# Two-layer trunk: attention plus gated linear recurrence, then grouped top-two mixture-of-experts

A Trainium2 kernel in Tile, and a series of changes to it. Each change is traced through the code, then its result is given.

Each of the two layers streams its mixer weights through slots of the SBUF tile `A`, splits them into high and low float32r parts, and computes attention, the gated recurrence and the output projection before a layer norm. A router then picks two of 32 experts per token, and the expert loop works on 32 gathered tokens at a time. Gate and up weights rotate through four `guslot` buffers and down weights through three `dslot` buffers, while matmul outputs pass through four PSUM slots of tag `misc` and accumulate in `yacc`. Experts with more than 32 tokens take further rounds in `overflow`, under a `tc.If` at the head of each trip. Tile orders engines by tracked accesses and slot releases, and `pin` keeps chosen instructions in program order.

## The inputs

The reference program's inputs, by name, type and shape:

~~~text
x: float32 [1, 256, 1024]
w_in: float32 [2, 1024, 5632]
w_sink: float32 [2, 8]
w_conv: float32 [2, 4, 1024]
b_conv: float32 [2, 1024]
w_rec_gate: float32 [2, 2, 8, 128, 128]
b_rec_gate: float32 [2, 2, 1024]
w_in_gate: float32 [2, 2, 8, 128, 128]
b_in_gate: float32 [2, 2, 1024]
lru_lambda: float32 [2, 2, 1024]
w_attn_o: float32 [2, 1024, 1024]
w_rnn_o: float32 [2, 1024, 1024]
w_out: float32 [2, 1024, 1024]
ln_g: float32 [2, 2, 1024]
ln_b: float32 [2, 2, 1024]
w_router_group: float32 [2, 1024, 4]
b_router_group: float32 [2, 4]
w_router_expert: float32 [2, 1024, 32]
b_router_expert: float32 [2, 32]
w_exp_gate: float32 [2, 32, 1024, 512]
w_exp_up: float32 [2, 32, 1024, 512]
w_exp_down: float32 [2, 32, 512, 1024]
~~~

## The kernel

This version passes the check below. Parts that the changes do not touch are left out, as marked.

~~~python
import math
from contextlib import ExitStack
import numpy as np
import concourse.bass as bass
import concourse.tile as tile
from concourse import mybir
from concourse._compat import with_exitstack
F32 = mybir.dt.float32
F32R = mybir.dt.float32r
BF16 = mybir.dt.bfloat16
I32 = mybir.dt.int32
AF = mybir.ActivationFunctionType
OP = mybir.AluOpType
AX = mybir.AxisListType
ET = mybir.EngineType
PSUM = bass.MemoryType.PSUM
P = 128
DEPTH = 2
D = 1024
T = 256
KC = D // P
HD = 128
NH = 8
NKV = 2
NE = 32
NG = 4
NR = 64
EPG = 8
FE = 512
FC = FE // P
CAP = 32
ALPHA = (2 * DEPTH) ** 0.25
LN_EPS = 1e-5
LRU_C = 8.0
SCALE = HD ** -0.5
NEG = -1e30
ITEMS = (["k", "v", "q0", "q1", "xr0", "yr0", "q2", "q3", "xr1", "yr1", "xr2", "yr2", "xr3", "yr3"]
         + [f"g{w}{j}" for j in range(4) for w in "ar"] + [f"ao{j}" for j in range(4)]
         + ["rn0", "rn1", "out0", "rn2", "out1", "rn3", "out2", "out3"])
NI = len(ITEMS)
POS = {n: i for i, n in enumerate(ITEMS)}
IW = 2048
NSLOT = 5
GW = 1024
AW = 12288
PIECE = 4096
NHL = 3
SCRATCH = 1024
PIPE = 8
# ... lines 50 to 62 left out
HI_DVE = range(8, 48, 2)
C_ID, C_COS, C_SIN, C_IOTA, C_D32, C_D4, C_AID, C_FOLD, C_BIT = 0, 128, 384, 640, 768, 800, 804, 932, 968
NC32 = 1000
HALF = NE // 2
B_ID, B_MASK, B_U, B_ONE = 0, 128, 640, 768
NCBF = 769
S_CONV, S_CB, S_BR, S_BI, S_LAM = 0, 32, 40, 56, 72
NSM = 88
class Lane:
    def __init__(self):
        self.now = 0.0
        self.live = []
    def add(self, gen, delay=0.0):
        self.live.append([self.now + delay, gen])
    def run(self, gen_due=None):
        progress = True
        while progress:
            progress = False
            for it in sorted(self.live, key=lambda t: t[0]):
                if it[0] <= self.now:
                    try:
                        it[0] = self.now + next(it[1])
                    except StopIteration:
                        self.live.remove(it)
                    progress = True
    def flush(self, gen=None):
        while any(gen is None or it[1] is gen for it in self.live):
            self.now = max(self.now, min(it[0] for it in self.live))
            self.run()
@with_exitstack
def trunk(ctx: ExitStack, tc: tile.TileContext, x_in, mixw, gatew, small, sink, lngb, rw, rb, wg, wu, wd,
# ... lines 94 to 96 left out
    const = ctx.enter_context(tc.tile_pool(name="const", bufs=1, side="left"))
    arena = ctx.enter_context(tc.tile_pool(name="arena", bufs=1, side="left", reuse_waits="tile"))
    x = const.tile([P, 2, D], F32, name="x")
    C = const.tile([P, NC32], F32, name="C")
    B = const.tile([P, NCBF], BF16, name="B")
    A = arena.tile([P, AW], F32, name="A")
    E = arena.tile([P, PIECE], F32, name="E")
    warm = const.tile([P, 4], F32, name="warm")
    ve.memset(warm, 1.0)
    sc.activation(warm[:, 1:2], warm[:, 0:1], AF.Tanh)
    epst = const.tile([P, 1], F32, name="epst")
# ... lines 108 to 124 left out
    sm = const.tile([P, NSM], F32, name="sm")
    sk = const.tile([P, NH], F32, name="sk")
    rwt = const.tile([P, KC, NR], F32, name="rw")
    rbt = const.tile([P, 1], F32, name="rb")
    lnc = const.tile([P, 2, KC], F32, name="lnc")
    def load_small(l):
        sp.dma_start(sm, small[l])
        sp.dma_start(sk, sink[l:l + 1, :].broadcast_to([P, NH]))
        sp.dma_start(rwt, rw[l].rearrange("(p k) n -> p k n", p=P))
        sp.dma_start(rbt, rb[l:l + 1, :].rearrange("o n -> n o"))
        sp.dma_start(lnc, lngb[l, 0].rearrange("j (p k) -> p j k", p=P))
    def pin(ins):
        return tc.keep_in_program_order(ins)
    def table(f):
        return pin(sc.activation(warm[:, 1:2], warm[:, 0:1], f))
    def keep_warm(ps, n, w=512):
        for _ in range(n):
            pin(pe.matmul(ps, identb, B[:, B_MASK:B_MASK + w], start=True, stop=True))
    spx = const.tile([P, 2, 16], F32, name="spx")
    hbx = const.tile([P, 32], F32, name="hbx")
    tmp = const.tile([P, 4, 16], F32, name="sptmp")
    nsk = const.tile([P, NH], F32, name="nsk")
    def prep(ps):
        for k in range(KC):
            pe.matmul(ps, rwt[:, k, :], lnc[:, 1, k:k + 1], start=(k == 0), stop=(k == KC - 1))
        ve.tensor_tensor(rbt[0:NR], rbt[0:NR], ps, OP.add)
        ve.tensor_tensor(rwt, rwt, lnc[:, 0, :, None].broadcast_to([P, KC, NR]), OP.mult)
        lam = sm[:, S_LAM:S_LAM + 16]
        ve.tensor_scalar(nsk[:, :], sk, -1.0, None, OP.mult)
        ve.tensor_scalar(hbx[:, :], sm[:, S_BR:S_BR + 32], 0.5, None, OP.mult)
        e, z, z2, r = (tmp[:, i, :] for i in range(4))
        ve.scalar_tensor_tensor(e, lam, -1.0, lam, OP.mult, OP.min)
        sc.activation(e, e, AF.Exp)
        ve.tensor_scalar(z, e, 2.0, None, OP.add)
        ve.reciprocal(z, z)
        ve.tensor_tensor(z, z, e, OP.mult)
        ve.tensor_tensor(z2, z, z, OP.mult)
        ve.tensor_scalar(r, z2, 1.0 / 15.0, 1.0 / 13.0, OP.mult, OP.add)
        for c in (1.0 / 11.0, 1.0 / 9.0, 1.0 / 7.0, 1.0 / 5.0, 1.0 / 3.0, 1.0):
            ve.tensor_tensor(r, r, z2, OP.mult)
            ve.tensor_scalar(r, r, c, None, OP.add)
        ve.scalar_tensor_tensor(r, z, 2.0, r, OP.mult, OP.mult)
        ve.tensor_scalar(z, lam, -1.0, 0.0, OP.mult, OP.max)
        ve.tensor_tensor(r, r, z, OP.add)
        ve.tensor_scalar(spx[:, 0, :], r, -LRU_C / 2, None, OP.mult)
        ve.tensor_scalar(spx[:, 1, :], r, LRU_C / 2, None, OP.mult)
    def aslot(i):
        return (i + 1) % NSLOT * IW
    def load_item(l, i, cs=slice(0, IW)):
        return sp.dma_start(A[:, aslot(i) + cs.start:aslot(i) + cs.stop], mixw[l, i][:, cs])
    def gslot(p):
        o = NSLOT * IW + (p % 2) * GW
        return A[:, o:o + GW]
    def load_gates(l, p):
        sp.dma_start(gslot(p), gatew[l, p])
    def halves(a):
        return [lambda j=j: a[:, 2 * j:2 * j + 2, :] for j in range(2)]
    def ln_stats(parts):
        st = const.tile([P, 2, 6], F32, tag="lnst", name="lnst", bufs=2)
        mv = const.tile([P, 5], F32, tag="lnmv", name="lnmv", bufs=2)
        for j in range(2):
            pin(ve.bn_stats(st[:, j, :], parts[j]()))
        pin(ve.bn_aggr(mv[:, 0:2], st))
        pin(sc.activation(mv[:, 2:3], mv[:, 1:2], AF.Sqrt, bias=epst))
        return mv
    def ln_r(mv):
        pin(ve.reciprocal(mv[:, 3:4], mv[:, 2:3]))
        pin(ve.scalar_tensor_tensor(mv[:, 4:5], mv[:, 0:1], -1.0, mv[:, 3:4], OP.mult, OP.mult))
    def ln_h(h, mv, dst):
        pin(sc.activation(dst, x[:, h, :], AF.Identity, bias=mv[:, 4:5], scale=mv[:, 3:4]))
    lns = const.tile([P, 4], F32, name="lns")
    def layer_norm(acc, gb, done):
        j4 = lambda a: a.rearrange("p (j c) -> p j c", j=4)
        def ln_a(h, mean, op):
            pin(ve.scalar_tensor_tensor(j4(x[:, h, :]), acc[h], mean, j4(gb[:, 0, :]), op, OP.mult))
        def ln_b(h, r, c0, c1):
            cs = slice(c0, c1)
            pin(ve.scalar_tensor_tensor(x[:, h, cs], x[:, h, cs], r, gb[:, 1, cs], OP.mult, OP.add))
            done(h, cs)
        total, nmean, dev, r = (lns[:, i:i + 1] for i in range(4))
        pin(sc.activation(j4(x[:, 1, :]), acc[1], AF.Copy, accum_out=total))
# ... lines 206 to 216 left out
    for b in range(2):
        load_item(0, 0, slice(b * 1024, b * 1024 + 1024))
    sp.dma_start(C[:, C_COS:], c32[:, C_COS:])
    sp.dma_start(B, cbf)
    load_item(0, 1)
    load_small(0)
# ... lines 223 to 225 left out
    for l in range(DEPTH):
        m0s, m1s, m2s, bs, es = (ExitStack() for _ in range(5))
        m0 = m0s.enter_context(tc.tile_pool(name=f"m0_{l}", bufs=1, side="right", reuse_waits="tile"))
        zps = m0s.enter_context(tc.tile_pool(name=f"zps{l}", bufs=4, space=PSUM, side="left", reuse_waits="tile"))
        m1 = m1s.enter_context(tc.tile_pool(name=f"m1_{l}", bufs=1, side="left", reuse_waits="tile"))
        X = arena.tile([P, 2 * PIECE], F32R, tag="X", name="xr")
        H = arena.tile([P, PIECE], F32R, tag="H", name="hr")
# ... lines 233 to 236 left out
        kT = m1.tile([P, NKV, T], F32, name="kT")
        vt = m1.tile([P, 2, NKV * HD], F32, name="vt")
        qT = m1.tile([P, NH, T], F32, name="qT")
        L = Lane()
        def hilo(hi, lo, src):
            sc.copy(hi, src)
            ve.tensor_tensor(lo, src, hi.bitcast(F32), OP.subtract)
        def zt():
            return zps.tile([P, 2, T], F32, tag="z", name="z")
        def bigt():
            return bigp[0].tile([P, 1024], F32, tag="big", name="big")
# ... lines 248 to 250 left out
        def split(later=False):
# ... lines 252 to 259 left out
            h_ = m0.tile([P, 1024], F32R, tag="wh", name="wh", bufs=NHL)
            l_ = m0.tile([P, 1024], F32R, tag="wl", name="wl", bufs=NHL)
            hi_ = (ve.tensor_copy if i in HI_DVE else sc.copy)(h_, src)
            if later:
                pin(hi_)
            hl[i] = (h_, l_)
            def low():
                lo_ = ve.tensor_tensor(l_, src, h_.bitcast(F32), OP.subtract)
                if later:
                    pin(lo_)
                if b == 1:
                    if it + NSLOT < NI:
                        load_item(l, it + NSLOT)
                    if it in (NI - 4, NI - 2):
                        load_gu0(int(it == NI - 2), wu if it == NI - 2 else wg)
                    if it == NI - 1:
                        load_d(0)
            return low if later else low()
        def zblock(i, z, mh, ml):
            b = blocks[i][1]
            h_, l_ = hl.pop(i)
            hv = h_.rearrange("p (k n) -> p k n", k=KC)
            lv = l_.rearrange("p (k n) -> p k n", k=KC)
            trio = ((hv, mh), (lv, mh), (hv, ml))
            todo = [(k, *t) for t in trio for k in range(KC)] if not i else [(k, *t) for k in range(KC) for t in trio]
            for c, (k, w, m) in enumerate(todo):
                pe.matmul(z[:, b, :], w[:, k, :], m[:, k, :], start=(c == 0), stop=(c == len(todo) - 1))
            L.now += 2.6
        def rope(dst, z):
            t1 = m1.tile([P, 2, T], F32, tag="rt", name="rt", bufs=1)
            ve.tensor_tensor(dst, z, cosT[:, None, :].broadcast_to([P, 2, T]), OP.mult)
            for a, b in ((0, 64), (64, 0)):
                ve.tensor_tensor(t1[a:a + 64], z[b:b + 64], sinT[b:b + 64, None, :].broadcast_to([64, 2, T]), OP.mult)
            ve.tensor_tensor(dst, dst, t1, OP.add)
        def vblock(i, zs):
            b = blocks[i][1]
            h_, l_ = hl.pop(i)
            for h in range(2):
                for k in range(4):
                    ts_, ws = slice(h * P, (h + 1) * P), slice(k * 256, (k + 1) * 256)
                    for c, (m, w) in enumerate(((xh, h_), (xl, h_), (xh, l_))):
                        pe.matmul(zs[h][:, 0, :], m[:, 4 * b + k, ts_], w[:, ws], start=(b + k + c == 0),
                                  stop=(b == 1 and k == 3 and c == 2))
            L.now += 2.6
        def attend(g, qt):
            S = bigt().rearrange("p (h k) -> p h k", h=4)
            for j in range(4):
                pe.matmul(S[:, j, :], qT[:, 4 * g + j, qt * P:(qt + 1) * P], kT[:, g, :], start=True, stop=False)
                ks = slice(P - qt * P, 2 * P - qt * P)
                pe.matmul(S[:, j, ks], identb, maskb[:, qt, ks], start=False, stop=True)
            L.now += 2.2
            yield 2.0
            st = m1.tile([P, 4, 4], F32, tag="ast", name="ast", bufs=2)
            pr = m1.tile([P, 4, T], F32, tag="pr", name="pr", bufs=1)
# ... lines 314 to 327 left out
            for c in range(2):
                for j in range(4):
                    pe.transpose(pt[:, c, j, :], pr[:, j, c * P:(c + 1) * P], ident)
            L.now += 0.9
            yield 1.0
            pts = m1.tile([P, 2, 4, P], F32, tag="pts", name="pts", bufs=1)
            sc.copy(pts, pt)
            yield 4.0
            o = zps.tile([P, 4, P], F32, tag="z", name="ao")
# ... lines 337 to 342 left out
        def attend2(g):
            for qt in range(2):
                yield from attend(g, qt)
                yield 0.0
        def conv(cp, z):
            xc = m1.tile([P, 2, T], F32, tag="xc", name="xc", bufs=2)
            for b in range(2):
                cb = 2 * cp + b
                cw = [sm[:, S_CONV + 8 * t + cb:S_CONV + 8 * t + cb + 1] for t in range(4)]
                sc.activation(xc[:, b, :], z[:, b, :], AF.Identity, bias=sm[:, S_CB + cb:S_CB + cb + 1], scale=cw[2])
                ve.scalar_tensor_tensor(xc[:, b, 2:T], z[:, b, 0:T - 2], cw[0], xc[:, b, 2:T], OP.mult, OP.add)
                ve.scalar_tensor_tensor(xc[:, b, 1:T], z[:, b, 0:T - 1], cw[1], xc[:, b, 1:T], OP.mult, OP.add)
                ve.scalar_tensor_tensor(xc[:, b, 0:T - 1], z[:, b, 1:T], cw[3], xc[:, b, 0:T - 1], OP.mult, OP.add)
            return xc
        def rnn(cp, xc, yz):
            gy = m1.tile([P, 2, T], F32, tag="gy", name="gy", bufs=2)
            sc.activation(gy, yz, AF.Gelu_apprx_tanh)
            gw = gslot(cp).rearrange("p (k d b n) -> p k d b n", k=2, d=2, b=2)
            tr = m1.tile([P, 2, 2, T], F32, tag="tr", name="tr", bufs=2)
            ti = m1.tile([P, 2, 2, T], F32, tag="ti", name="ti", bufs=2)
            for b in range(2):
                cb = 2 * cp + b
                G = bigt().rearrange("p (k d t) -> p k d t", k=2, d=2)
                for kd in range(2):
                    for d in range(2):
                        pe.matmul(G[:, kd, d, :], gw[:, kd, d, b, :], xc[:, b, :], start=True, stop=True)
                L.now += 1.75
                if b == 1 and cp + 2 < 4:
# ... lines 371 to 379 left out
            th = m1.tile([P, 2, 2, T], F32, tag="th", name="th", bufs=1)
            a2 = m1.tile([P, 2, 2, T], F32, tag="a2", name="a2", bufs=1)
# ... lines 382 to 388 left out
            for b in range(2):
                ve.scalar_tensor_tensor(ti[:, b], ti[:, b], 1.0, xc[:, b:b + 1, :].broadcast_to([P, 2, T]), OP.add, OP.mult)
            yield 2.6
            ve.scalar_tensor_tensor(a2, a2, 1.0, th, OP.add, OP.mult)
# ... lines 393 to 404 left out
            rdone.add(cp)
        rdone = set()
        ms = {}
        def load_gu0(i, w):
            pin(sp.dma_start(A[:, i * PIECE:(i + 1) * PIECE], w[l, 0].rearrange("(p k) f -> p (k f)", p=P)))
        guslot = [A[:, 0:2 * PIECE], None, None, None]
        dslot = [A[:, 2 * PIECE:3 * PIECE], E, None]
        def load_gu(e):
            s = guslot[e % 4]
            for i, w in ((0, wg), (1, wu)):
                pin(sp.dma_start(s[:, i * PIECE:(i + 1) * PIECE], w[l, e].rearrange("(p k) f -> p (k f)", p=P)))
        def load_d(e):
            parts = 2 if e == NE - 1 else 1
            w = PIECE // parts
            for i in range(parts):
                cs = slice(i * w, i * w + w)
                pin(sp.dma_start(dslot[e % 3][:, cs], wd[l, e].rearrange("(p c) n -> p (c n)", p=P)[:, cs]))
        lows = []
        warm_ps = zps.tile([P, 512], F32, tag="z", name="scr")
        if not l:
            for _ in range(NW9[2]):
                pin(pe.matmul(warm_ps[:, 0:P], ident, ident, start=True, stop=True))
        else:
            table(AF.Sqrt)
            lows.append(split(True))
            keep_warm(warm_ps, NW7)
            layer_norm(acc, gb, lambda h, cs: None)
            ys.close()
            lows += [split(True) for _ in range(NHL - 2)]
        ys = ExitStack()
        bigp = [m1s.enter_context(tc.tile_pool(name=f"big{l}", bufs=2, space=PSUM, side="right", reuse_waits="tile"))]
        xlo = []
        for h in range(2):
            big = bigp[0].tile([P, 2, 4, P], F32, tag="big", name="xtp")
            for k4 in range(2):
                ps = big[:, k4]
                for j in range(4):
                    k = 4 * k4 + j
                    pin(pe.transpose(ps[:, j, :], x[:, h, k * P:(k + 1) * P], ident))
                hi, lo = (t[:, 4 * k4:4 * k4 + 4, h * P:(h + 1) * P] for t in (xh, xl))
                xlo.append((hi, lo, ps))
            if l and not h:
                keep_warm(warm_ps, NW8)
            if not l:
                for _ in range(NW9[h]):
                    pin(pe.matmul(warm_ps[:, 0:P], ident, ident, start=True, stop=True))
        for c, (hi, lo, ps) in enumerate(xlo):
            if c == 3 and l:
                lows.pop(0)()
            pin((ve.tensor_copy if c == 3 else sc.copy)(hi, ps))
            if not l:
                pin(ve.tensor_tensor(lo, ps, hi.bitcast(F32), OP.subtract))
        for hi, lo, ps in xlo if l else ():
            pin(ve.tensor_tensor(lo, ps, hi.bitcast(F32), OP.subtract))
        for f in lows:
            f()
# ... lines 461 to 464 left out
        if l:
            load_item(l, 4)
        load_d(1)
        acc = gb = m2 = None
        at_gens, rn_gens = [], []
        zcur = None
        for i, (n, b) in enumerate(blocks):
            kind = n.rstrip("0123")
            j = int(n[-1]) if n[-1].isdigit() else 0
            if kind in ("xr", "yr") and j >= 2:
                while j - 2 not in rdone:
                    L.flush(rn_gens[j - 2])
            if n == "ao0" and b == 0:
                L.flush()
                m1s.close()
                ops = m2s.enter_context(tc.tile_pool(name=f"ops{l}", bufs=1, space=PSUM, side="right", reuse_waits="tile"))
                bp = bs.enter_context(tc.tile_pool(name=f"bp{l}", bufs=1, side="left", reuse_waits="tile"))
                guslot[1] = bp.tile([P, 2 * PIECE], F32, name="gu1")
                load_gu(1)
                m2 = m2s.enter_context(tc.tile_pool(name=f"m2_{l}", bufs=1, side="left", reuse_waits="tile"))
                gb = m2.tile([P, 2, D], F32, name="gb1")
                sp.dma_start(gb, lngb[l, 0:1].broadcast_to([P, 2, D]))
                acc = [[ops.tile([P, 512], F32, name=f"acc{h}{q}") for q in range(2)] for h in range(2)]
            if kind == "out":
                mh, ml = ms[j][2:]
                todo = [(b, h, q) for h in range(2) for q in range(2)]
                if n == "out3":
                    todo = [(bb, h, q) for h in range(2) for q in range(2) for bb in range(2)] if b else []
                for bb, h, q in todo:
                    h_, l_ = hl[i - b + bb]
# ... lines 495 to 499 left out
            elif kind == "v":
                if b == 0:
                    zcur = [zt(), zt()]
                vblock(i, zcur)
            else:
                if b == 0:
                    zcur = zt()
# ... lines 507 to 509 left out
            if b == 1:
                if n == "ao3":
                    guslot[2] = arena.tile([P, 2 * PIECE], F32, tag="X", name="gu2")
                    load_gu(2)
            if not l and n == "k" and b == 1:
                prep(zps.tile([P, 512], F32, tag="z", name="ps")[0:NR, 0:1])
            if b == 1:
# ... lines 517 to 519 left out
                elif kind == "v":
                    for h in range(2):
                        sc.copy(vt[:, h, :], z[h][:, 0, :])
                elif kind == "q":
                    rope(qT[:, 2 * j:2 * j + 2, :], z)
# ... lines 525 to 532 left out
                elif kind == "ga":
                    sga = m0.tile([P, 2, T], F32, tag="sga", name="sga", bufs=4)
                    sc.activation(sga, z, AF.Tanh, scale=0.5)
                    ms[j] = [sga]
                elif kind == "gr":
                    sgr = m0.tile([P, 2, T], F32, tag="sgr", name="sgr", bufs=4)
# ... lines 539 to 542 left out
                elif kind == "rn":
# ... lines 544 to 546 left out
                    mh = m2.tile([P, 2, T], F32R, tag="mh", name="mh", bufs=2)
                    ml = m2.tile([P, 2, T], F32R, tag="ml", name="ml", bufs=2)
# ... lines 549 to 554 left out
        ep = es.enter_context(tc.tile_pool(name=f"ep{l}", bufs=1, side="right", reuse_waits="tile"))
        eps = es.enter_context(tc.tile_pool(name=f"eps{l}", bufs=4, space=PSUM, side="left", reuse_waits="tile"))
        guslot[3] = ep.tile([P, 2 * PIECE], F32, name="gu3")
        load_gu(3)
        def misc():
            return eps.tile([P, 512], F32, tag="misc", name="misc")
        dslot[2] = H = arena.tile([P, PIECE], F32, tag="H", name="hf")
# ... lines 562 to 566 left out
        def flip(h):
            for k4 in range(2):
                ps = misc()
                for j in range(4):
                    pin(pe.transpose(ps[:, j * P:(j + 1) * P], xn[:, h, 4 * k4 + j::KC], ident))
                o, i_ = xT[:, h, 4 * k4:4 * k4 + 4, :], ps.rearrange("p (j t) -> p j t", j=4)
                pin((ve.tensor_copy if k4 else sc.copy)(o, i_))
        lt = ep.tile([P, 2, P], F32, name="lt")
        neg, one = ep.tile([P, NG], F32, name="neg"), ep.tile([P, NE], F32, name="one")
        pin(ve.memset(neg, NEG))
        pin(ve.memset(one, 1.0))
        def logits(h):
            keep_warm(scr, NW2[h])
            ps = misc()[:, 0:P]
            for k in range(KC):
                o = k % 2 * NR
                pin(pe.matmul(ps[o:o + NR], rwt[:, k, :], xT[:, h, k, :], start=(k < 2), stop=(k >= KC - 2),
                              tile_position=(0, o)))
            pin(ve.tensor_scalar(lt[:, h, :], ps, rbt, None, OP.add))
        def logits_fold(h):
            pin(pe.matmul(lg[:, h, :], lt[:, h, :], fold, start=True, stop=True))
        def residual(h, q):
            v = x[:, h, q * 512:(q + 1) * 512]
            pin(ve.scalar_tensor_tensor(v, v, ALPHA, acc[h][q], OP.mult, OP.add))
            return v
# ... lines 592 to 599 left out
        for h in range(2):
            gp.tensor_tensor(x[:, h, :], xn[:, h], gb[:, 0, :], OP.mult)
            if h:
                flip(1)
            gp.tensor_tensor(x[:, h, :], x[:, h, :], gb[:, 1, :], OP.add)
        logits_fold(0)
        logits(1)
        logits_fold(1)
        load_d(2)
        m2s.close()
        yps_ = ys.enter_context(tc.tile_pool(name=f"yacc{l}", bufs=1, space=PSUM, side="right", reuse_waits="tile"))
        et = es.enter_context(tc.tile_pool(name=f"et{l}", bufs=1, side="right", reuse_waits="tile"))
        yacc = yps_.tile([P, 4, 2, 256], F32, name="yacc")
        acc = [yacc[:, :, h, :] for h in range(2)]
        def acc_init(h):
            for j in range(4):
                pin(pe.matmul(yacc[:, j, h, :], aident, x[:, h, j * 256:(j + 1) * 256], start=(h == 0), stop=False))
        acc_init(0)
        keep_warm(scr, NW3)
        acc_init(1)
        keep_warm(scr, NW14)
        table(AF.Exp)
        W, R = (ep.tile([P, 2, NE], F32, name=n) for n in ("W", "R"))
        g4, ge, el, oh0, oh1, ab, sc_ = ([ep.tile([P, n], t, name=f"{nm}{h}") for h in range(2)] for nm, n, t in (
            ("g4", NG, F32), ("ge", NG, F32), ("el", NE, F32), ("oh0", NE, F32), ("oh1", NE, F32), ("ab", NE, BF16),
            ("rs", 4, F32)))
        gm, m1_, m2_, t0, t1, t2 = ([ep.tile([P, 1], F32, name=f"{nm}{h}") for h in range(2)]
                                    for nm in ("gm", "mx1", "mx2", "t0", "t1", "t2"))
        def pick(h):
# ... lines 629 to 632 left out
            yield lambda: ve.scalar_tensor_tensor(g4[h], g4[h], t0[h], neg, OP.is_lt, OP.mult)
            yield lambda: ve.tensor_tensor(el[h].rearrange("p (g e) -> p g e", g=NG),
                                   lg[:, h, NG:].rearrange("p (g e) -> p g e", g=NG),
                                   g4[h][:, :, None].broadcast_to([P, NG, EPG]), OP.add)
            yield lambda: ve.tensor_reduce(m1_[h], el[h], AX.X, OP.max)
            yield lambda: ve.scalar_tensor_tensor(oh0[h], el[h], m1_[h], d32, OP.is_equal, OP.mult)
            yield lambda: ve.tensor_reduce(t1[h], oh0[h], AX.X, OP.max)
            yield lambda: ve.scalar_tensor_tensor(oh0[h], oh0[h], t1[h], one, OP.is_equal, OP.mult)
            yield lambda: ve.scalar_tensor_tensor(el[h], oh0[h], 2.0 * NEG, el[h], OP.mult, OP.add)
            yield lambda: ve.tensor_reduce(m2_[h], el[h], AX.X, OP.max)
            yield lambda: ve.scalar_tensor_tensor(oh1[h], el[h], m2_[h], d32, OP.is_equal, OP.mult)
            yield lambda: ve.tensor_reduce(t2[h], oh1[h], AX.X, OP.max)
            yield lambda: ve.scalar_tensor_tensor(ab[h], oh1[h], t2[h], oh0[h], OP.is_equal, OP.add)
# ... lines 646 to 648 left out
        rp = misc()[:, 0:96].rearrange("p (h n) -> p h n", h=3)
        pe.matmul(rp[:, 0, :], upper, ab[0], start=True, stop=True)
        pe.matmul(rp[:, 1, :], onesb, ab[0], start=True, stop=False)
        pe.matmul(rp[:, 1, :], upper, ab[1], start=False, stop=True)
        pe.matmul(rp[:, 2, :], onesb, ab[0], start=True, stop=False)
        pe.matmul(rp[:, 2, :], onesb, ab[1], start=False, stop=True)
        for h in range(2):
            ve.scalar_tensor_tensor(ge[h], lg[:, h, 0:NG], gm[h], one[:, 0:NG], OP.subtract, OP.mult)
            ve.tensor_tensor(sc_[h][:, 0:1], m2_[h], m1_[h], OP.subtract)
            sc.activation(ge[h], ge[h], AF.Exp)
            sc.activation(sc_[h][:, 0:1], sc_[h][:, 0:1], AF.Exp)
        for h in range(2):
            pin(ve.scalar_tensor_tensor(R[:, h], rp[:, h, :], 1.0, ab[h], OP.add, OP.mult))
        mask = et.tile([1, 2], I32, name="mask")
        count = et.tile([1, NE], I32, name="count")
        fl = et.tile([1, NE], F32, name="fl")
        mf = et.tile([1, 2], F32, name="mf")
        def flags():
            n = rp[0:1, 2, :]
            pin(ve.scalar_tensor_tensor(fl, n, CAP + 0.5, bits, OP.is_gt, OP.mult))
            pin(ve.tensor_reduce(mf, fl.rearrange("p (h n) -> p h n", h=2), AX.X, OP.add))
            pin(ve.tensor_copy(mask, mf))
            pin(ve.tensor_copy(count, n))
        def router_rest():
            for h in range(2):
                dm, gv, w1, w2 = (sc_[h][:, i:i + 1] for i in range(4))
                pin(ve.tensor_reduce(gv, ge[h], AX.X, OP.add))
                pin(ve.scalar_tensor_tensor(w1, dm, 1.0, gv, OP.add, OP.mult))
                pin(ve.reciprocal(w1, w1))
                pin(ve.tensor_tensor(w2, w1, dm, OP.mult))
                pin(ve.tensor_scalar(oh1[h], oh1[h], t2[h], w2, OP.is_equal, OP.mult))
                pin(ve.scalar_tensor_tensor(W[:, h], oh0[h], w1, oh1[h], OP.mult, OP.add))
        def onehot(r, t=""):
            oh = et.tile([P, 2, CAP], F32, tag="oh" + t, name="oh", bufs=1 if t else 2)
            for h in range(2):
                pin(ve.tensor_scalar(oh[:, h], iota4[:, 0:CAP], r[h], None, OP.is_equal))
            return oh
        def ranks(e):
            return [R[:, h, e:e + 1] for h in range(2)]
        keep_warm(scr, NW4)
        last = {}
        def gather(oh, t=""):
            ps = misc()
            for h in range(2):
                for j in range(4):
                    last["pe"] = pe.matmul(ps[32 * j:32 * j + 32, 0:2 * P], oh[:, h], x[:, h, j * 256:(j + 1) * 256],
                                           start=(h == 0), stop=(h == 1), tile_position=(0, 32 * j))
            xg = et.tile([P, KC, CAP], F32, tag="xg" + t, name="xg", bufs=1)
            last["ve"] = pin(ve.transpose(xg, ps[:, 0:2 * P].rearrange("p (m k) -> p k m", k=KC)))
            return xg
        def spread(r, e, t=""):
            pws = et.tile([P, 2, P], F32, tag="pws" + t, name="pws", bufs=1)
            pw = et.tile([P, T], F32, tag="pw" + t, name="pw", bufs=1)
            tp = misc()
            for h in range(2):
                ve.tensor_scalar(pws[:, h], iota4, r[h], W[:, h, e:e + 1], OP.is_equal, OP.mult)
                last["pe"] = pe.transpose(tp[:, h * P:(h + 1) * P], pws[:, h], ident)
            last["ve"] = ve.tensor_copy(pw, tp[:, 0:T])
            return pw
        def views(e):
            return (guslot[e % 4].rearrange("p (w k f) -> p w k f", w=2, k=KC),
                    dslot[e % 3].rearrange("p (c n) -> p c n", c=FC))
        def expert_gu(e, xg, then=None):
            Wgu, Wd = views(e)
            gu = misc()
            for k in range(KC):
                for j in range(4):
                    ins = pe.matmul(gu[32 * j:32 * j + 32, 0:2 * P], xg[:, k, :],
                              Wgu[:, :, k, j * P:(j + 1) * P], start=(k == 0), stop=(k == KC - 1),
                              tile_position=(0, 32 * j))
                    if then and not k and not j:
                        then(e, ins)
            return gu
        def expert_mid(gu, t="", hp=None):
            sg = et.tile([P, P], F32, tag="sg" + t[:1], name="esg", bufs=1)
            sc.activation(sg, gu[:, 0:P], AF.Silu)
            ve.tensor_tensor(sg, sg, gu[:, P:2 * P], OP.mult)
            if hp is None:
                hp = et.tile([P, FC, CAP], F32, tag="hp" + t, name="hp", bufs=1)
            last["ve"] = ve.transpose(hp, sg.rearrange("p (m c) -> p c m", c=FC))
            return hp
        def expert_down(e, hp, t=""):
            Wgu, Wd = views(e)
            yp = misc()
            for c in range(FC):
                for j in range(4):
                    last["pe"] = pe.matmul(yp[32 * j:32 * j + 32, 0:256], hp[:, c, :],
                                           Wd[:, c, j * 256:(j + 1) * 256], start=(c == 0), stop=(c == FC - 1),
                                           tile_position=(0, 32 * j))
            y = et.tile([P, 256], F32, tag="y" + t, name="y", bufs=1)
            last["sc"] = sc.copy(y[:, 0:P], yp[:, 0:P])
            last["ve"] = ve.tensor_copy(y[:, P:], yp[:, P:256])
            return y
        def combine(pw, y, last, then=None):
            for r in range(2):
                for j in range(4):
                    h, g = r, slice(32 * j, 32 * j + 32)
                    ins = pe.matmul(yacc[:, j, h, :], pw[g, h * P:(h + 1) * P], y[g, :], start=False, stop=last and r == 1,
                                    tile_position=(32 * j, 0))
                    if then:
                        then(ins)
                        then = None
        def after_all():
            st = ExitStack()
            for n in last:
                st.enter_context(tc.issue_after(last[n].ins))
            return st
        def hint(e, ins):
            with tc.issue_after(ins.ins):
                tc.mark_branch_hint_location(f"over{l}_{e}", hint="LikelyTaken", engines=[ET.PE])
        def beyond(e, b, n):
            rb = et.tile([P, 2], F32, tag=f"rb{n}", name="rb", bufs=1)
            ve.tensor_scalar(rb, R[:, :, e], -float(CAP * b), None, OP.add)
            r = [rb[:, h:h + 1] for h in range(2)]
            return r, onehot(r, f"o{n}")
        def extra_up(e, oho, n):
            return expert_mid(expert_gu(e, gather(oho, "o")), f"o{n}")
        def extra_down(e, r, hp):
            po = spread(r, e, "o")
            combine(po, expert_down(e, hp, "o"), False)
        def overflow(e, release):
# ... lines 770 to 774 left out
            def more(b):
                if b * CAP < T:
                    with tc.If(n > b * CAP):
                        r, oho = beyond(e, b, 3)
                        extra_down(e, r, extra_up(e, oho, 3))
                        more(b + 1)
            h2 = et.tile([P, FC, CAP], F32, tag="hpo2", name="hp", bufs=1)
# ... lines 782 to 784 left out
            release()
            extra_down(e, r1, h1)
            with tc.If(n > 2 * CAP):
                extra_down(e, r2, h2)
        gb = A[:, 0:2 * D].rearrange("p (j d) -> p j d", j=2)
        GB = et.tile([16, P], F32, name="GB")
        gbw = et.tile([P, 2 * D], F32, name="gbw")
        def bcast_gb(i):
            ps = misc()
            for r in range(4 * i, 4 * i + 4):
                pe.matmul(ps[:, r % 4 * P:(r % 4 + 1) * P], ident[0:16, r:r + 1].broadcast_to([16, P]), GB,
                          start=True, stop=True)
            sc.copy(gbw[:, i * 512:(i + 1) * 512], ps)
        oh = onehot(ranks(0))
        flags()
        xg = gather(oh)
        oh = onehot(ranks(1))
        router_rest()
        table(AF.Silu)
# ... lines 804 to 809 left out
        for e in range(NE):
            with tc.If((masks[e // HALF] >> (e % HALF)) & 1, preferred_fallthrough_block=True, label=f"over{l}_{e}") as arm:
                overflow(e, lambda: e + 4 < NE and load_gu(e + 4))
            if e + 4 < NE:
                with arm.Else():
                    load_gu(e + 4)
            ahead = (lambda ins, e=e: hint(e + 1, ins)) if e + 1 < NE else None
            table(AF.Silu)
            hp = expert_mid(gu)
            if e:
                combine(pw, y, False, ahead)
                ahead = None
            if e + 1 < NE:
                xg = gather(oh)
                if ahead:
                    ahead(last["pe"])
            if e + 2 < NE:
                oh = onehot(ranks(e + 2))
            pw = spread(ranks(e), e)
            if e == 4 and l + 1 < DEPTH:
                prep(misc()[0:NR, 0:1])
            y = expert_down(e, hp)
            if e + 3 < NE:
                load_d(e + 3)
            if e == 8:
                pin(sp.dma_start(GB, lngb[l, 1].rearrange("j (q d) -> (j q) d", d=P)))
            if e in range(NE - 12, NE - 8):
                bcast_gb(e - NE + 12)
            if e == NE - 4:
                for j in range(2):
                    sc.copy(gb[:, j, :], gbw[:, j * D:(j + 1) * D])
                for i in range(3 if l + 1 < DEPTH else 0):
                    pin(load_item(l + 1, i))
            if e == NE - 2 and l + 1 < DEPTH:
                pin(load_item(l + 1, 3))
            if e + 1 < NE:
                gu = expert_gu(e + 1, xg)
        combine(pw, y, True)
        es.close()
        bs.close()
    table(AF.Sqrt)
    layer_norm(acc, gb, lambda h, cs: sp.dma_start(out[h * P:(h + 1) * P, cs], x[:, h, cs]))
    ys.close()
def _consts():
# ... lines 854 to 860 left out
    c[:, C_IOTA:C_IOTA + P] = np.arange(P) % CAP + 1
    c[:, C_D32:C_D32 + NE] = NE - np.arange(NE)
    c[:, C_D4:C_D4 + NG] = NG - np.arange(NG)
    c[:, C_AID:C_AID + P] = np.eye(P) * np.float32(ALPHA)
    c[:, C_BIT:C_BIT + NE] = 2.0 ** (np.arange(NE) % HALF)
    for o in (0, NR):
        c[o:o + NG + NE, C_FOLD:C_FOLD + NG + NE] = np.eye(NG + NE)
    b = np.zeros((P, NCBF), np.float32)
    b[:, B_ID:B_ID + P] = np.eye(P)
# ... lines 870 to 875 left out
def _layout(a):
# ... lines 877 to 879 left out
    for n, w, cnt in (("q", 256, 4), ("k", 256, 1), ("v", 256, 1), ("xr", 256, 4), ("yr", 256, 4), ("ga", 256, 4), ("gr", 256, 4)):
        for j in range(cnt):
            cols[n + (str(j) if cnt > 1 else "")] = off
            off += w
    mw = np.empty((DEPTH, NI, P, IW), np.float32)
    def colblock(w, o):
        return w[:, o:o + 256].reshape(KC, P, 2, P).transpose(1, 2, 0, 3).reshape(P, IW)
    for l in range(DEPTH):
        for i, n in enumerate(ITEMS):
# ... lines 889 to 894 left out
            elif n[:2] == "rn":
                mw[l, i] = colblock(a["w_rnn_o"][l], 256 * int(n[2]))
            else:
                j = int(n[3])
                mw[l, i] = a["w_out"][l][256 * j:256 * j + 256].reshape(2, P, D).transpose(1, 0, 2).reshape(P, IW)
    gw = np.stack([a["w_rec_gate"], a["w_in_gate"]], 1).reshape(DEPTH, 2, 2, 4, 2, P, P)
    gw = gw.transpose(0, 3, 5, 1, 2, 4, 6).reshape(DEPTH, 4, P, GW)
    def chan(v):
        return v.reshape(DEPTH, -1, P).transpose(0, 2, 1)
# ... lines 904 to 906 left out
    rw = np.zeros((DEPTH, D, NR), np.float32)
    rw[:, :, 0:NG], rw[:, :, NG:NG + NE] = a["w_router_group"], a["w_router_expert"]
    rb = np.zeros((DEPTH, P), np.float32)
    rb[:, 0:NG], rb[:, NG:NG + NE] = a["b_router_group"], a["b_router_expert"]
    c32, cbf = _consts()
    return [a["x"].reshape(T, D), mw, gw, small, a["w_sink"], lngb, rw, rb, a["w_exp_gate"], a["w_exp_up"],
            a["w_exp_down"], c32, cbf]
def kernel(**inputs):
# ... lines 915 to 919 left out
    for i, v in enumerate(_layout(a)):
        v = np.ascontiguousarray(v)
        arrays[f"in_{i}_dram"] = v
        args.append(nc.dram_tensor(f"in_{i}_dram", v.shape, mybir.dt.from_np(v.dtype), kind="ExternalInput").ap())
    args.append(nc.dram_tensor("out_0_dram", (T, D), F32, kind="ExternalOutput").ap())
# ... lines 925 to 929 left out
~~~

## The check

Each version is built for the chip and then run in the instruction-level simulator with its race detector on. The run must end, and the outputs must be finite and agree with the reference within bounds. A version can fail by a data race (a PSUM bank conflict among them), a semaphore race, a deadlock, NaN or inf, wrong values, a read of memory that it has not written, or a refusal by the build. The simulator fills memory that was never written with NaN and refuses most reads of bytes that still belong to an earlier tile. Tile gives a tile its slot at its first write; tiles of one tag take their slots in the order in which the code first writes them, while other ready work may be reordered; a deadlock over slots is found when the kernel is built.

## Change 1, to the kernel above

~~~diff
--- before.py
+++ after.py
@@ -408,7 +408,7 @@
         def load_gu0(i, w):
             pin(sp.dma_start(A[:, i * PIECE:(i + 1) * PIECE], w[l, 0].rearrange("(p k) f -> p (k f)", p=P)))
         guslot = [A[:, 0:2 * PIECE], None, None, None]
-        dslot = [A[:, 2 * PIECE:3 * PIECE], E, None]
+        dslot = [A[:, 2 * PIECE:3 * PIECE], E, None, None]
         def load_gu(e):
             s = guslot[e % 4]
             for i, w in ((0, wg), (1, wu)):
@@ -418,7 +418,7 @@
             w = PIECE // parts
             for i in range(parts):
                 cs = slice(i * w, i * w + w)
-                pin(sp.dma_start(dslot[e % 3][:, cs], wd[l, e].rearrange("(p c) n -> p (c n)", p=P)[:, cs]))
+                pin(sp.dma_start(dslot[e % 4][:, cs], wd[l, e].rearrange("(p c) n -> p (c n)", p=P)[:, cs]))
         lows = []
         warm_ps = zps.tile([P, 512], F32, tag="z", name="scr")
         if not l:
@@ -571,7 +571,7 @@
                     pin(pe.transpose(ps[:, j * P:(j + 1) * P], xn[:, h, 4 * k4 + j::KC], ident))
                 o, i_ = xT[:, h, 4 * k4:4 * k4 + 4, :], ps.rearrange("p (j t) -> p j t", j=4)
                 pin((ve.tensor_copy if k4 else sc.copy)(o, i_))
-        lt = ep.tile([P, 2, P], F32, name="lt")
+        lt = m2.tile([P, 2, P], F32, name="lt")
         neg, one = ep.tile([P, NG], F32, name="neg"), ep.tile([P, NE], F32, name="one")
         pin(ve.memset(neg, NEG))
         pin(ve.memset(one, 1.0))
@@ -609,6 +609,7 @@
         m2s.close()
         yps_ = ys.enter_context(tc.tile_pool(name=f"yacc{l}", bufs=1, space=PSUM, side="right", reuse_waits="tile"))
         et = es.enter_context(tc.tile_pool(name=f"et{l}", bufs=1, side="right", reuse_waits="tile"))
+        dslot[3] = et.tile([P, PIECE], F32, name="d3")
         yacc = yps_.tile([P, 4, 2, 256], F32, name="yacc")
         acc = [yacc[:, :, h, :] for h in range(2)]
         def acc_init(h):
@@ -618,6 +619,7 @@
         keep_warm(scr, NW3)
         acc_init(1)
         keep_warm(scr, NW14)
+        load_d(3)
         table(AF.Exp)
         W, R = (ep.tile([P, 2, NE], F32, name=n) for n in ("W", "R"))
         g4, ge, el, oh0, oh1, ab, sc_ = ([ep.tile([P, n], t, name=f"{nm}{h}") for h in range(2)] for nm, n, t in (
@@ -686,6 +688,8 @@
         def ranks(e):
             return [R[:, h, e:e + 1] for h in range(2)]
         keep_warm(scr, NW4)
+        pws = et.tile([P, 2, P], F32, name="pws")
+        sg = et.tile([P, P], F32, name="esg")
         last = {}
         def gather(oh, t=""):
             ps = misc()
@@ -697,7 +701,6 @@
             last["ve"] = pin(ve.transpose(xg, ps[:, 0:2 * P].rearrange("p (m k) -> p k m", k=KC)))
             return xg
         def spread(r, e, t=""):
-            pws = et.tile([P, 2, P], F32, tag="pws" + t, name="pws", bufs=1)
             pw = et.tile([P, T], F32, tag="pw" + t, name="pw", bufs=1)
             tp = misc()
             for h in range(2):
@@ -707,7 +710,7 @@
             return pw
         def views(e):
             return (guslot[e % 4].rearrange("p (w k f) -> p w k f", w=2, k=KC),
-                    dslot[e % 3].rearrange("p (c n) -> p c n", c=FC))
+                    dslot[e % 4].rearrange("p (c n) -> p c n", c=FC))
         def expert_gu(e, xg, then=None):
             Wgu, Wd = views(e)
             gu = misc()
@@ -720,7 +723,6 @@
                         then(e, ins)
             return gu
         def expert_mid(gu, t="", hp=None):
-            sg = et.tile([P, P], F32, tag="sg" + t[:1], name="esg", bufs=1)
             sc.activation(sg, gu[:, 0:P], AF.Silu)
             ve.tensor_tensor(sg, sg, gu[:, P:2 * P], OP.mult)
             if hp is None:
@@ -788,13 +790,12 @@
                 extra_down(e, r2, h2)
         gb = A[:, 0:2 * D].rearrange("p (j d) -> p j d", j=2)
         GB = et.tile([16, P], F32, name="GB")
-        gbw = et.tile([P, 2 * D], F32, name="gbw")
         def bcast_gb(i):
             ps = misc()
             for r in range(4 * i, 4 * i + 4):
-                pe.matmul(ps[:, r % 4 * P:(r % 4 + 1) * P], ident[0:16, r:r + 1].broadcast_to([16, P]), GB,
-                          start=True, stop=True)
-            sc.copy(gbw[:, i * 512:(i + 1) * 512], ps)
+                pin(pe.matmul(ps[:, r % 4 * P:(r % 4 + 1) * P], ident[0:16, r:r + 1].broadcast_to([16, P]), GB,
+                          start=True, stop=True))
+            pin(sc.copy(gb[:, i // 2, i % 2 * 512:(i % 2 + 1) * 512], ps))
         oh = onehot(ranks(0))
         flags()
         xg = gather(oh)
@@ -829,15 +830,14 @@
             if e == 4 and l + 1 < DEPTH:
                 prep(misc()[0:NR, 0:1])
             y = expert_down(e, hp)
-            if e + 3 < NE:
-                load_d(e + 3)
+            if e + 4 < NE:
+                load_d(e + 4)
             if e == 8:
                 pin(sp.dma_start(GB, lngb[l, 1].rearrange("j (q d) -> (j q) d", d=P)))
-            if e in range(NE - 12, NE - 8):
-                bcast_gb(e - NE + 12)
+            if NE - 4 <= e < NE - 2:
+                for i in range(2):
+                    bcast_gb(2 * (e - NE + 4) + i)
             if e == NE - 4:
-                for j in range(2):
-                    sc.copy(gb[:, j, :], gbw[:, j * D:(j + 1) * D])
                 for i in range(3 if l + 1 < DEPTH else 0):
                     pin(load_item(l + 1, i))
             if e == NE - 2 and l + 1 < DEPTH:
~~~

The change adds a fourth down-weight buffer `d3`, moves `lt` to `m2`, makes `pws` and `sg` single tiles shared by main and overflow paths, and drops `gbw` so `bcast_gb` writes `gb` directly. Two things are to be checked: whether `pws` and `sg`, first written inside `overflow`'s `tc.If`, are validly held for every later use, and whether `bcast_gb` writes `gb` only after `guslot[0]`'s last read.

`sg = et.tile([P, P], F32, name="esg")` is now one tile, written in code order first by `expert_mid` of an overflow round inside the `tc.If`, then by the main `hp = expert_mid(gu)` after it. Both write the same bytes, so the main `sc.activation(sg, gu[:, 0:P], AF.Silu)` must follow the block. An overflow round calls `misc()` in `gather`, `expert_gu`, `spread` and `expert_down`: four tiles for the four slots of `eps`. The `tc.If` is scheduled as one unit, so it starts only with four slots free.

In the first trip `gu` holds one slot, leaving three. Only the main activation and `ve.tensor_tensor(sg, sg, gu[:, P:2 * P], OP.mult)` release `gu`. They wait for the block through `sg`, and the block waits for the slot of `gu`. The circle closes at the first `tc.If`. `pws` merely makes the main `spread` wait as well.

`gb` lies in `guslot[0]`, whose last expert is 28; `bcast_gb` is called in trips 28 and 29, behind those reads. The deadlock is over `misc`.

Verdict: it deadlocks.

Result: the version deadlocked.

~~~text
DeadlockException: Deadlock detected!
Tile misc_2868 (needed by I-2846, BassTileConditionalBlock from kernel.py::812) is waiting for a slot of tag 'misc' (without tag= or offset=, a tile's tag is its name) of pool 'eps0' (bufs=4); only 1 of that tag's slots is held (by misc_2779), but this control-flow block can't start until as many are free as its body uses.
If the tiles on a line above must be live at the same time, raise bufs= for their tag or give some of them another tag.
  line 925, in kernel: with tile.TileContext(nc) as tc:
~~~

## Change 2, to the kernel above

~~~diff
--- before.py
+++ after.py
@@ -408,7 +408,7 @@
         def load_gu0(i, w):
             pin(sp.dma_start(A[:, i * PIECE:(i + 1) * PIECE], w[l, 0].rearrange("(p k) f -> p (k f)", p=P)))
         guslot = [A[:, 0:2 * PIECE], None, None, None]
-        dslot = [A[:, 2 * PIECE:3 * PIECE], E, None]
+        dslot = [A[:, 2 * PIECE:3 * PIECE], E, None, None]
         def load_gu(e):
             s = guslot[e % 4]
             for i, w in ((0, wg), (1, wu)):
@@ -418,7 +418,7 @@
             w = PIECE // parts
             for i in range(parts):
                 cs = slice(i * w, i * w + w)
-                pin(sp.dma_start(dslot[e % 3][:, cs], wd[l, e].rearrange("(p c) n -> p (c n)", p=P)[:, cs]))
+                pin(sp.dma_start(dslot[e % 4][:, cs], wd[l, e].rearrange("(p c) n -> p (c n)", p=P)[:, cs]))
         lows = []
         warm_ps = zps.tile([P, 512], F32, tag="z", name="scr")
         if not l:
@@ -571,7 +571,7 @@
                     pin(pe.transpose(ps[:, j * P:(j + 1) * P], xn[:, h, 4 * k4 + j::KC], ident))
                 o, i_ = xT[:, h, 4 * k4:4 * k4 + 4, :], ps.rearrange("p (j t) -> p j t", j=4)
                 pin((ve.tensor_copy if k4 else sc.copy)(o, i_))
-        lt = ep.tile([P, 2, P], F32, name="lt")
+        lt = m2.tile([P, 2, P], F32, name="lt")
         neg, one = ep.tile([P, NG], F32, name="neg"), ep.tile([P, NE], F32, name="one")
         pin(ve.memset(neg, NEG))
         pin(ve.memset(one, 1.0))
@@ -609,6 +609,8 @@
         m2s.close()
         yps_ = ys.enter_context(tc.tile_pool(name=f"yacc{l}", bufs=1, space=PSUM, side="right", reuse_waits="tile"))
         et = es.enter_context(tc.tile_pool(name=f"et{l}", bufs=1, side="right", reuse_waits="tile"))
+        dslot[3] = et.tile([P, PIECE], F32, name="d3")
+        load_d(3)
         yacc = yps_.tile([P, 4, 2, 256], F32, name="yacc")
         acc = [yacc[:, :, h, :] for h in range(2)]
         def acc_init(h):
@@ -661,7 +663,7 @@
             pin(ve.scalar_tensor_tensor(R[:, h], rp[:, h, :], 1.0, ab[h], OP.add, OP.mult))
         mask = et.tile([1, 2], I32, name="mask")
         count = et.tile([1, NE], I32, name="count")
-        fl = et.tile([1, NE], F32, name="fl")
+        fl = el[0][0:1, :]
         mf = et.tile([1, 2], F32, name="mf")
         def flags():
             n = rp[0:1, 2, :]
@@ -707,7 +709,7 @@
             return pw
         def views(e):
             return (guslot[e % 4].rearrange("p (w k f) -> p w k f", w=2, k=KC),
-                    dslot[e % 3].rearrange("p (c n) -> p c n", c=FC))
+                    dslot[e % 4].rearrange("p (c n) -> p c n", c=FC))
         def expert_gu(e, xg, then=None):
             Wgu, Wd = views(e)
             gu = misc()
@@ -735,7 +737,7 @@
                     last["pe"] = pe.matmul(yp[32 * j:32 * j + 32, 0:256], hp[:, c, :],
                                            Wd[:, c, j * 256:(j + 1) * 256], start=(c == 0), stop=(c == FC - 1),
                                            tile_position=(0, 32 * j))
-            y = et.tile([P, 256], F32, tag="y" + t, name="y", bufs=1)
+            y = et.tile([P, 256], F32, tag="pwso" if t else "y", name="y", bufs=1)
             last["sc"] = sc.copy(y[:, 0:P], yp[:, 0:P])
             last["ve"] = ve.tensor_copy(y[:, P:], yp[:, P:256])
             return y
@@ -788,13 +790,12 @@
                 extra_down(e, r2, h2)
         gb = A[:, 0:2 * D].rearrange("p (j d) -> p j d", j=2)
         GB = et.tile([16, P], F32, name="GB")
-        gbw = et.tile([P, 2 * D], F32, name="gbw")
         def bcast_gb(i):
             ps = misc()
             for r in range(4 * i, 4 * i + 4):
-                pe.matmul(ps[:, r % 4 * P:(r % 4 + 1) * P], ident[0:16, r:r + 1].broadcast_to([16, P]), GB,
-                          start=True, stop=True)
-            sc.copy(gbw[:, i * 512:(i + 1) * 512], ps)
+                pin(pe.matmul(ps[:, r % 4 * P:(r % 4 + 1) * P], ident[0:16, r:r + 1].broadcast_to([16, P]), GB,
+                          start=True, stop=True))
+            pin(sc.copy(gb[:, i // 2, i % 2 * 512:(i % 2 + 1) * 512], ps))
         oh = onehot(ranks(0))
         flags()
         xg = gather(oh)
@@ -829,15 +830,14 @@
             if e == 4 and l + 1 < DEPTH:
                 prep(misc()[0:NR, 0:1])
             y = expert_down(e, hp)
-            if e + 3 < NE:
-                load_d(e + 3)
+            if e + 4 < NE:
+                load_d(e + 4)
             if e == 8:
                 pin(sp.dma_start(GB, lngb[l, 1].rearrange("j (q d) -> (j q) d", d=P)))
-            if e in range(NE - 12, NE - 8):
-                bcast_gb(e - NE + 12)
+            if NE - 4 <= e < NE - 2:
+                for i in range(2):
+                    bcast_gb(2 * (e - NE + 4) + i)
             if e == NE - 4:
-                for j in range(2):
-                    sc.copy(gb[:, j, :], gbw[:, j * D:(j + 1) * D])
                 for i in range(3 if l + 1 < DEPTH else 0):
                     pin(load_item(l + 1, i))
             if e == NE - 2 and l + 1 < DEPTH:
~~~

The change adds a fourth down-weight buffer `d3`, moves `lt` to `m2`, places `fl` in `el[0]`, gives the overflow `y` the tag `pwso`, and replaces `gbw` by direct writes to `gb`. Two things are to be checked: whether the overflow `pws` and `y` are never needed at once in their one slot, and whether `bcast_gb` writes `gb` only after `guslot[0]`'s last read.

In `extra_down`, `po = spread(r, e, "o")` stands before `expert_down(e, hp, "o")`, so tag `pwso` is first written by `pws` and then by `y`. Each takes 256 floats, 1024 bytes per partition. Two `pe.transpose` calls read `pws` into `tp`; from there the values live in `po`, under tag `pwo`. `y` then takes the slot, and `combine` reads it. A next round's `pws` waits for that `combine`, which needs nothing from the later `pws`. The uses form a line without a circle.

`gb` is columns 0 to 2047 of `A`, inside `guslot[0]`, columns 0 to 8191, used by experts 0, 4, up to 28. Expert 28's main read stands at the end of trip 27, its overflow read in the `tc.If` opening trip 28. `bcast_gb` pieces 0 and 1 come later in trip 28, pieces 2 and 3 in trip 29, so tracked accesses make each copy wait for those reads. `e + 4 < NE` is false at 28, so no weights return, and `load_item` 0 to 2 writes columns 2048 to 8191. Both places hold.

Verdict: it passes the check.

Result: the version passed the check.

## Change 3, on top of change 2

~~~diff
--- before.py
+++ after.py
@@ -722,7 +722,7 @@
                         then(e, ins)
             return gu
         def expert_mid(gu, t="", hp=None):
-            sg = et.tile([P, P], F32, tag="sg" + t[:1], name="esg", bufs=1)
+            sg = et.tile([P, P], F32, tag="sg", name="esg", bufs=1)
             sc.activation(sg, gu[:, 0:P], AF.Silu)
             ve.tensor_tensor(sg, sg, gu[:, P:2 * P], OP.mult)
             if hp is None:
~~~

The change gives the `sg` tile of `expert_mid` one tag with one buffer for both the main path and the overflow path. Two things are to be checked: whether the slot can pass between tiles inside and outside the `tc.If` of `overflow` without a circular wait, and whether each `sg` is read by its `ve.transpose` before the next `sc.activation` writes that slot.

Tag `sg` now has one slot, and tiles of one tag are first written in code order. In trip 0 the overflow round's `sg`, inside the `tc.If`, precedes the `sg` of the main `hp = expert_mid(gu)`. That round also calls `misc()` four times, in `gather`, `expert_gu`, `spread` and `expert_down`, against `bufs=4`. As the `tc.If` is one scheduling unit, it starts only when all four are free.

`gu` holds one of them, so three are free. It is released by the main `sc.activation(sg, gu[:, 0:P], AF.Silu)` and the multiply after it, which need a main `sg`. That `sg` stands behind the block's `sg`, and the block stands behind `gu`: a circle. The main `spread` of trip 0 can write its `pws`, but its `tp` queues behind the block's `misc` tiles, so `pws` keeps its only slot and the `pws` of trip 1 waits too.

At the second place one slot makes each new `sg` wait for the earlier `ve.transpose`. The values are safe, but the schedule cannot advance.

Verdict: it deadlocks.

Result: the version deadlocked.

~~~text
DeadlockException: Deadlock detected!
Tile pws_4299 (needed by I-4302, InstTensorScalarPtr from kernel.py::706) is waiting for a slot of tag 'pws' (without tag= or offset=, a tile's tag is its name) of pool 'et0' (bufs=1); all of that tag's slots are held by pws_3531.
Tile misc_2865 (needed by I-2843, BassTileConditionalBlock from kernel.py::812) is waiting for a slot of tag 'misc' (without tag= or offset=, a tile's tag is its name) of pool 'eps0' (bufs=4); only 1 of that tag's slots is held (by misc_2776), but this control-flow block can't start until as many are free as its body uses.
If the tiles on a line above must be live at the same time, raise bufs= for their tag or give some of them another tag.
  line 925, in kernel: with tile.TileContext(nc) as tc:
~~~

## Change 4, on top of change 2

~~~diff
--- before.py
+++ after.py
@@ -688,6 +688,8 @@
         def ranks(e):
             return [R[:, h, e:e + 1] for h in range(2)]
         keep_warm(scr, NW4)
+        pws = et.tile([P, 2, P], F32, name="pws")
+        sg = et.tile([P, P], F32, name="esg")
         last = {}
         def gather(oh, t=""):
             ps = misc()
@@ -699,7 +701,6 @@
             last["ve"] = pin(ve.transpose(xg, ps[:, 0:2 * P].rearrange("p (m k) -> p k m", k=KC)))
             return xg
         def spread(r, e, t=""):
-            pws = et.tile([P, 2, P], F32, tag="pws" + t, name="pws", bufs=1)
             pw = et.tile([P, T], F32, tag="pw" + t, name="pw", bufs=1)
             tp = misc()
             for h in range(2):
@@ -722,7 +723,6 @@
                         then(e, ins)
             return gu
         def expert_mid(gu, t="", hp=None):
-            sg = et.tile([P, P], F32, tag="sg" + t[:1], name="esg", bufs=1)
             sc.activation(sg, gu[:, 0:P], AF.Silu)
             ve.tensor_tensor(sg, sg, gu[:, P:2 * P], OP.mult)
             if hp is None:
@@ -737,7 +737,7 @@
                     last["pe"] = pe.matmul(yp[32 * j:32 * j + 32, 0:256], hp[:, c, :],
                                            Wd[:, c, j * 256:(j + 1) * 256], start=(c == 0), stop=(c == FC - 1),
                                            tile_position=(0, 32 * j))
-            y = et.tile([P, 256], F32, tag="pwso" if t else "y", name="y", bufs=1)
+            y = et.tile([P, 256], F32, tag="y" + t, name="y", bufs=1)
             last["sc"] = sc.copy(y[:, 0:P], yp[:, 0:P])
             last["ve"] = ve.tensor_copy(y[:, P:], yp[:, P:256])
             return y
~~~

The change allocates `pws` and `sg` once, before the expert loop, for both the main and overflow paths, and returns the overflow `y` to a tag of its own. Two things are to be checked: whether the separate overflow `y` fits in `et` beside `d3`, and whether `pws` and `sg`, first written inside the `tc.If` of `overflow`, are validly held for every later use.

In the version it starts from, the affected tags of `et` take 1024 bytes each for `pws`, `pwso` and `y` and 512 each for `sg` and `sgo`: 4096 per partition. They become `pws`, `y` and `yo` at 1024 and `esg` at 512, which is 3584. The pool shrinks by 512 bytes, so the separate `y` fits beside `d3`.

`sg` is one tile whose accesses in `overflow` stand in code before the main `sc.activation(sg, gu[:, 0:P], AF.Silu)`. Rewriting the same tile, the main activation must follow the whole `tc.If`. An overflow round draws four tiles from `misc()`, for `gather`, `expert_gu`, `spread` and `expert_down`, and `eps` has four slots. Nothing outside interleaves with the block, so it needs four free before it starts.

On entering trip 0 `gu` occupies one, leaving three. `gu` is freed only by the main activation and the multiply by `gu[:, P:2 * P]`. Both wait on `sg`, hence on the block, while the block waits on `gu`. Neither can move: the build deadlocks on `misc`.

Verdict: it deadlocks.

Result: the version deadlocked.

~~~text
DeadlockException: Deadlock detected!
Tile misc_2867 (needed by I-2845, BassTileConditionalBlock from kernel.py::812) is waiting for a slot of tag 'misc' (without tag= or offset=, a tile's tag is its name) of pool 'eps0' (bufs=4); only 1 of that tag's slots is held (by misc_2778), but this control-flow block can't start until as many are free as its body uses.
If the tiles on a line above must be live at the same time, raise bufs= for their tag or give some of them another tag.
  line 925, in kernel: with tile.TileContext(nc) as tc:
~~~
